# A change to a kernel

A Trainium2 kernel in Tile. Each change is traced through the code before it is run; then its result is given, and at the end why.

## The inputs

From the reference program:

~~~python
D_MODEL = 2048
BATCH = 1
SEQ = 256
DEPTH = 1
ATTN_HEADS = 8
ATTN_HEAD_DIM = 128
MOBA_BLOCK = 256
MOBA_TOPK = 3
MOBA_Q_CHUNK = 64
REL_BUCKETS = 32
REL_MAX_DIST = 128
RET_HEADS = 8
RET_KEY_DIM = 128
RET_VAL_DIM = 256
RET_CHUNK = 128
ROPE_BASE = 10000.0
FFN_DIM = 5632
CONV_WIDTH = 3
EPS = 1e-6
ATTN_WIDTH = ATTN_HEADS * ATTN_HEAD_DIM
RET_QK_WIDTH = RET_HEADS * RET_KEY_DIM
RET_V_WIDTH = RET_HEADS * RET_VAL_DIM
IN_SPLITS = (ATTN_WIDTH, ATTN_WIDTH, ATTN_WIDTH, RET_QK_WIDTH, RET_QK_WIDTH,
             RET_V_WIDTH, RET_V_WIDTH, D_MODEL, D_MODEL)
IN_WIDTH = sum(IN_SPLITS)
N_MOD = 6
kernel_name = "hybrid_moba_retention_block"
_drawn_inputs = setup_inputs
def setup_inputs(seed: int = 0) -> dict:
    key = jax.random.key(seed)
    ks = jax.random.split(key, 18)
    f32 = jnp.float32
    L = DEPTH
    def nrm(k, shape, scale):
        return jax.random.normal(k, shape, f32) * scale
    return {
        "x": nrm(ks[0], (BATCH, SEQ, D_MODEL), 1.0),
        "c": nrm(ks[1], (BATCH, D_MODEL), 1.0),
        "w_ada": nrm(ks[2], (L, D_MODEL, N_MOD * D_MODEL), D_MODEL ** -0.5),
        "b_ada": nrm(ks[3], (L, N_MOD * D_MODEL), 0.01),
        "norm1_g": 1.0 + nrm(ks[4], (L, D_MODEL), 0.02),
        "w_in": nrm(ks[5], (L, D_MODEL, IN_WIDTH), D_MODEL ** -0.5),
        "q_norm_g": 1.0 + nrm(ks[6], (L, ATTN_HEAD_DIM), 0.02),
        "k_norm_g": 1.0 + nrm(ks[7], (L, ATTN_HEAD_DIM), 0.02),
        "rel_bias": nrm(ks[8], (REL_BUCKETS, ATTN_HEADS), 0.3),
        "ret_norm_g": 1.0 + nrm(ks[9], (L, RET_V_WIDTH), 0.02),
        "w_attn_br": nrm(ks[10], (L, ATTN_WIDTH, D_MODEL), ATTN_WIDTH ** -0.5),
        "w_ret_br": nrm(ks[11], (L, RET_V_WIDTH, D_MODEL), RET_V_WIDTH ** -0.5),
        "w_o": nrm(ks[12], (L, D_MODEL, D_MODEL), D_MODEL ** -0.5),
        "norm2_g": 1.0 + nrm(ks[13], (L, D_MODEL), 0.02),
        "w_up": nrm(ks[14], (L, D_MODEL, 2 * FFN_DIM), D_MODEL ** -0.5),
        "conv_w": nrm(ks[15], (L, CONV_WIDTH, 2 * FFN_DIM), CONV_WIDTH ** -0.5),
        "conv_b": nrm(ks[16], (L, 2 * FFN_DIM), 0.01),
        "w_down": nrm(ks[17], (L, FFN_DIM, D_MODEL), FFN_DIM ** -0.5),
    }
def setup_inputs(seed=0):
    import zlib
    import numpy as np
    out = dict(_drawn_inputs(seed))
    spreads = {}
    factors = {'b_ada': 3.424,
     'norm1_g': 5.321,
     'q_norm_g': 8.0,
     'k_norm_g': 8.0,
     'rel_bias': 10.779,
     'ret_norm_g': 8.0,
     'norm2_g': 14.28,
     'conv_b': 33.289}
    for name, (base, spread) in spreads.items():
        noise = np.random.default_rng([zlib.crc32(name.encode()), seed]).standard_normal(out[name].shape)
        drawn = base * np.exp(spread * noise) if base else spread * noise
        out[name] = __import__('jax').numpy.asarray(drawn.astype(out[name].dtype))
    for name, factor in factors.items():
        out[name] = (out[name] * factor).astype(out[name].dtype)
    return out
~~~

## The kernel

This version passes the check below.

~~~python
import math
from contextlib import ExitStack
import numpy as np
import concourse.bass as bass
import concourse.tile as tile
from concourse import mybir
from concourse.masks import make_identity
from concourse._compat import with_exitstack
F32 = mybir.dt.float32
F32R = mybir.dt.float32r
AF = mybir.ActivationFunctionType
ALU = mybir.AluOpType
AX = mybir.AxisListType
P = 128
D = 2048
S = 256
KC = D // P
HEADS = 8
FFN = 5632
FT = FFN // P
NADA = 6 * D // P
EPS = 1e-6
NG = 6
NB = 512
STEPS = ((0, 3), (3, 6), (6, 11))
K2 = STEPS[-1][1]
ADA_FIRST = 0.75
ADA_RATE = 0.46
ADA_LAST = 0.38
SIDE_AHEAD = 150
FH = FT // 2
MASKED = -1e30
C_BADA = 0
C_G1 = C_BADA + NADA
C_G2 = C_G1 + KC
C_GR = C_G2 + KC
C_CW = C_GR + KC
C_CB = C_CW + 2 * FT * 3
C_GQ = C_CB + 2 * FT
C_GK = C_GQ + 1
N_SMALL = C_GK + 1
class Side:
    def __init__(self, tc, width):
        self.tc = tc
        self.width, self.active, self.queue = width, [], []
        self.paced, self.rate, self.due = None, 0.0, 0.0
    def add(self, gen):
        self.queue.append(gen)
    def pace(self, gen, rate):
        self.paced, self.rate, self.due = gen, rate, 0.0
    def until(self, done):
        while self.paced is not None and not done():
            if next(self.paced, self) is self:
                self.paced = None
    def pump(self, n=1.0):
        while len(self.active) < self.width and self.queue:
            self.active.append([self.queue.pop(0), 0])
        for e in list(self.active):
            e[1] -= n
            if e[1] <= 0:
                with self.tc.high_priority(offset=SIDE_AHEAD):
                    e[1] = next(e[0], None)
                if e[1] is None:
                    self.active.remove(e)
        self.due += self.rate * n
        while self.paced is not None and self.due >= 1:
            self.due -= 1
            next(self.paced, None)
    def drain(self):
        while self.active or self.queue:
            self.pump()
@with_exitstack
def block_kernel(ctx, tc, a, out):
    nc = tc.nc
    cpool = ctx.enter_context(tc.tile_pool(name="cpool", bufs=1))
    upool = ctx.enter_context(tc.tile_pool(name="upool", bufs=46))
    wpool = ctx.enter_context(tc.tile_pool(name="wpool", bufs=4))
    tpool = ctx.enter_context(tc.tile_pool(name="tpool", bufs=6))
    spool = ctx.enter_context(tc.tile_pool(name="spool", bufs=12))
    psum = ctx.enter_context(tc.tile_pool(name="psum", bufs=8, space=bass.MemoryType.PSUM))
    dpool = ctx.enter_context(tc.tile_pool(name="dpool", bufs=1, space=bass.MemoryType.DRAM))
    side = Side(tc, 2)
    def unit(name, dt=F32, shape=(P, 2, S)):
        return upool.tile(list(shape), dt, tag="u", name=name)
    def tmp(name, shape=(P, S), dt=F32):
        return tpool.tile(list(shape), dt, tag="t", name=name)
    def small(name, w):
        return spool.tile([P, w], F32, tag="s", name=name)
    def bank(name):
        return psum.tile([P, 512], F32, tag="ps", name=name)
    c4 = tmp("c4", (4, 512))
    nc.sync.dma_start(c4, a["c"].rearrange("o (p n) -> (o p) n", p=4))
    sm = cpool.tile([P, N_SMALL], F32, name="sm")
    nc.scalar.dma_start(sm[:, :C_CW], a["small"][:, :C_CW])
    xT = cpool.tile([P, KC, S], F32, tag="x", name="xT")
    for q in range(4):
        nc.sync.dma_start(xT[:, 4 * q:4 * q + 4, :], a["xT"][:, 4 * q:4 * q + 4, :])
    ones = cpool.tile([P, P], F32, name="ones")
    nc.vector.memset(ones, 1.0)
    ident = cpool.tile([P, P], F32, name="ident")
    make_identity(nc, ident)
    eps = cpool.tile([P, 1], F32, name="eps")
    nc.vector.memset(eps, EPS)
    parts = cpool.tile([P, NADA, 2], F32, name="parts")
    mod = cpool.tile([P, NADA], F32, name="mod")
    def split(hi, lo, src):
        nc.scalar.copy(hi, src)
        nc.vector.tensor_tensor(lo, src, hi.bitcast(F32), op=ALU.subtract)
    def row_selectors(name, rows, first, n):
        t = tmp(name, (rows, n, P), F32R)
        nc.scalar.copy(t, ident[:rows, first:first + n].unsqueeze(2).to_broadcast([rows, n, P]))
        return t
    warm = small("warm", 1)
    nc.scalar.activation(warm, eps, AF.Silu)
    crow = cpool.tile([P, D], F32, name="crow")
    sel4 = row_selectors("sel4", 4, 0, 4)
    c4h = tmp("c4h", (4, 512), F32R)
    c4l = tmp("c4l", (4, 512), F32R)
    split(c4h, c4l, c4)
    for q in range(4):
        ps = bank(f"c_{q}")
        nc.tensor.matmul(ps, sel4[:, q], c4h, start=True, stop=False)
        nc.tensor.matmul(ps, sel4[:, q], c4l, start=False, stop=True)
        nc.scalar.activation(crow[:, q * 512:(q + 1) * 512], ps, AF.Silu)
    def chunk(dram, c0, w):
        return dram[c0 * P:(c0 + w) * P].rearrange("(p c) -> p c", p=P)
    def load_split(src, w, name):
        raw = wpool.tile([P, 1024], F32, tag="raw", name=f"raw_{name}", bufs=9)
        nc.sync.dma_start(raw[:, :w], src)
        hi = wpool.tile([P, 1024], F32R, tag="hi", name=f"hi_{name}")
        lo = wpool.tile([P, 1024], F32R, tag="lo", name=f"lo_{name}")
        split(hi[:, :w], lo[:, :w], raw[:, :w])
        return hi, lo
    def ada(jt, pin=False):
        for h in range(2):
            t = wpool.tile([P, 1024], F32, tag="raw", name=f"ada_{jt}_{h}", bufs=9)
            nc.sync.dma_start(t, a["w_ada"][jt, h])
            ins = nc.vector.scalar_tensor_tensor(t, t, 1.0, crow[:, h * 1024:(h + 1) * 1024],
                                                 op0=ALU.mult, op1=ALU.mult, accum_out=parts[:, jt, h:h + 1])
            if pin:
                tc.keep_in_program_order(ins)
            yield
    def mods_of(eng, j0, n):
        m = mod[:, j0:j0 + n]
        eng.tensor_tensor(m, parts[:, j0:j0 + n, 0], parts[:, j0:j0 + n, 1], op=ALU.add)
        eng.tensor_tensor(m, m, sm[:, C_BADA + j0:C_BADA + j0 + n], op=ALU.add)
    def scales_of(eng, j0, n, g_col):
        m = mod[:, j0:j0 + n]
        eng.tensor_scalar_add(m, m, 1.0)
        eng.tensor_tensor(m, m, sm[:, g_col:g_col + n], op=ALU.mult)
    def tok(act, part, t):
        return act[part][:, t * P:(t + 1) * P]
    def row_chunk(ps, hi, lo, acts, k0, n, m):
        def one(t, k, part, w, first, last):
            nc.tensor.matmul(ps[t], tok(acts[k0 + k], part, t), w[:, k * NB:(k + 1) * NB], start=first, stop=last)
        order = []
        if k0 + m == n:
            for t in range(2):
                order += [(t, k, part, hi) for k in range(m) for part in range(2)] + [(t, k, 0, lo) for k in range(m)]
        else:
            order += [(t, k, part, hi) for k in range(m) for t in range(2) for part in range(2)]
            order += [(t, k, 0, lo) for k in range(m) for t in range(2)]
        for i, (t, k, part, w) in enumerate(order):
            left = [o for o in order[i + 1:] if o[0] == t]
            one(t, k, part, w, k0 + k == 0 and part == 0 and w is hi, k0 + m == n and not left)
    def row_block(dram, acts, name):
        ps = [bank(f"{name}_{t}") for t in range(2)]
        n = len(acts)
        for k0 in range(0, n, 2):
            m = min(2, n - k0)
            hi, lo = load_split(chunk(dram, k0 * NB, m * NB), m * NB, f"{name}_{k0}")
            row_chunk(ps, hi, lo, acts, k0, n, m)
            side.pump(m / 2)
        return ps
    def rstd_of(dst, src, scale):
        nc.scalar.activation(dst, src, AF.Sqrt, bias=eps[:dst.shape[0]], scale=scale)
        nc.vector.reciprocal(dst, dst)
    sums = []
    for q in range(8):
        sq = tmp(f"sq1_{q}", (P, 2, S))
        xq = xT[:, 2 * q:2 * q + 2, :]
        if q == 7:
            nc.vector.tensor_tensor(sq, xq, xq, op=ALU.mult)
        else:
            nc.scalar.activation(sq, xq, AF.Square)
        if q > 1:
            nc.vector.tensor_tensor(sq, sq, sums.pop(0), op=ALU.add)
        sums.append(sq)
    nc.vector.tensor_tensor(sums[1], sums[0], sums[1], op=ALU.add)
    nc.scalar.activation(warm, crow[:, D - 1:], AF.Sqrt, bias=eps, scale=0.0)
    stat = bank("stat1")
    for k in range(2):
        nc.tensor.matmul(stat[:, :S], ones, sums[1][:, k, :], start=(k == 0), stop=(k == 1))
    rstd = cpool.tile([P, S], F32, name="rstd")
    h1 = []
    def norm_tile(k):
        eng = nc.vector if k < 2 else nc.gpsimd
        mods_of(eng, KC + k, 1)
        mods_of(eng, k, 1)
        scales_of(eng, KC + k, 1, C_G1 + k)
        t = tmp(f"ht_{k}")
        eng.tensor_tensor(t, xT[:, k, :], rstd, op=ALU.mult)
        nc.scalar.activation(t, t, AF.Identity, bias=mod[:, k:k + 1], scale=mod[:, KC + k:KC + k + 1])
        h = unit(f"h1_{k}", F32R)
        split(h[:, 0], h[:, 1], t)
        return h[:, 0], h[:, 1]
    def modulated():
        for k in range(KC):
            yield from ada(KC + k, pin=(k == 0))
            yield from ada(k, pin=(k == 0))
            h1.append(norm_tile(k))
    side.pace(modulated(), ADA_FIRST)
    for _ in range(2):
        next(side.paced)
    rstd_of(rstd, stat[:, :S], 1.0 / D)
    acc = [[None, None] for _ in range(2 * NG)]
    for step, (ka, kb) in enumerate(STEPS):
        for g in range(NG):
            banks = [[bank(f"g{step}_{g}_{j}_{t}") for t in range(2)] for j in range(2)]
            for k in range(ka, kb):
                side.until(lambda: len(h1) > k)
                hi, lo = load_split(a["w_g"][k, g], 1024, f"g_{g}_{k}")
                for part, w in ((0, hi), (1, hi), (0, lo)):
                    for t in range(2):
                        for j in range(2):
                            nc.tensor.matmul(banks[j][t], tok(h1[k], part, t), w[:, j * NB:(j + 1) * NB],
                                             start=(k == ka and part == 0 and w is hi),
                                             stop=(k == kb - 1 and w is lo))
                side.pump()
            for j in range(2):
                for t in range(2):
                    n = 2 * g + j
                    if step == 0:
                        acc[n][t] = unit(f"acc_{n}_{t}", shape=(P, NB))
                        nc.scalar.copy(acc[n][t], banks[j][t])
                    elif j == 0:
                        e = tmp(f"ev{step}_{n}_{t}", (P, NB))
                        nc.scalar.copy(e, banks[j][t])
                        nc.gpsimd.tensor_tensor(acc[n][t], acc[n][t], e, op=ALU.add)
                    else:
                        nc.vector.tensor_tensor(acc[n][t], banks[j][t], acc[n][t], op=ALU.add)
    side.until(lambda: len(h1) == KC)
    mods = [2 * KC]
    def rest_of_mod():
        for jt in range(2 * KC, 6 * KC):
            yield from ada(jt, pin=True)
            if jt % KC == KC - 1:
                j0 = jt + 1 - KC
                mods_of(nc.gpsimd, j0, KC)
                if j0 == 4 * KC:
                    scales_of(nc.gpsimd, j0, KC, C_G2)
            mods[0] = jt + 1
    def finish_block(n):
        ps = row_block(a["w_pair"][n], h1[K2:], f"fp_{n}")
        for t in range(2):
            nc.vector.tensor_tensor(acc[n][t], ps[t], acc[n][t], op=ALU.add)
        return acc[n]
    x2 = cpool.tile([P, 2, D], F32, tag="x", name="x2")
    cosT = cpool.tile([P, 2, P // 2], F32, name="cosT")
    sinT = cpool.tile([P, 2, P], F32, name="sinT")
    for dst, src in ((sm[:, C_CW:], a["small"][:, C_CW:]), (cosT.rearrange("p t d -> p (t d)"), a["cos"]),
                     (sinT.rearrange("p t d -> p (t d)"), a["sin"]), (x2[:, 0], a["x"][0]), (x2[:, 1], a["x"][1])):
        nc.gpsimd.tensor_copy(dst[:, :1], acc[0][0][:, :1])
        nc.sync.dma_start(dst, src)
    def heads_of(n, name, scale=None):
        us = []
        for i in range(2):
            pt = bank(f"{name}_t{n}_{i}")
            for j in range(2):
                for t in range(2):
                    s = slice((2 * i + j) * P, (2 * i + j + 1) * P)
                    nc.tensor.transpose(pt[:, (2 * j + t) * P:(2 * j + t + 1) * P], acc[n][t][:, s], ident)
            u = unit(f"{name}_{n}_{i}", shape=(P, NB))
            if scale is None:
                nc.scalar.copy(u, pt)
            else:
                nc.scalar.activation(u, pt, AF.Copy, scale=scale)
            us.append(u)
        return us
    heads = 2 * HEADS
    ssq1 = cpool.tile([P, 2, heads], F32, name="ssq1")
    gg = cpool.tile([P, 1], F32, name="gg")
    qT, kT = [None] * 4, [None] * 4
    def query_heads(n):
        for t in range(2):
            sq = tmp(f"qksq_{n}_{t}", (P, NB))
            nc.scalar.activation(sq, acc[n][t], AF.Square)
            nc.vector.tensor_reduce(ssq1[:, t, 4 * n:4 * n + 4], sq.rearrange("p (h d) -> p h d", d=P), axis=AX.X,
                                    op=ALU.add)
        yield 1
        if n < 2:
            qT[2 * n:2 * n + 2] = heads_of(n, "q")
            yield 1
    def key_scales():
        rstd_of(ssq1.rearrange("p t h -> p (t h)"), ssq1.rearrange("p t h -> p (t h)"), 1.0 / P)
        nc.vector.scalar_tensor_tensor(gg, sm[:, C_GQ:C_GQ + 1], P ** -0.5, sm[:, C_GK:C_GK + 1],
                                       op0=ALU.mult, op1=ALU.mult)
        for n in range(2, 4):
            for t in range(2):
                k = acc[n][t].rearrange("p (h d) -> p h d", d=P)
                nc.gpsimd.tensor_tensor(k, k, ssq1[:, t, 4 * n:4 * n + 4].unsqueeze(2).to_broadcast([P, 4, P]),
                                        op=ALU.mult)
        yield 3
        for n in range(2, 4):
            kT[2 * n - 4:2 * n - 2] = heads_of(n, "k", gg)
            yield 1
    for n in range(4):
        finish_block(n)
        side.add(query_heads(n))
    side.drain()
    rel = cpool.tile([32, HEADS], F32, name="rel")
    nc.sync.dma_start(rel, a["rel_bias"])
    onehot = tmp("onehot", (32, 383))
    nc.sync.dma_start(onehot, a["onehot"])
    maskrow = tmp("maskrow", (HEADS, 383))
    nc.sync.dma_start(maskrow, a["maskrow"])
    bdram = dpool.tile([HEADS, 383], F32, name="bdram")
    def bias_rows():
        psr = bank("psr")
        nc.tensor.matmul(psr[:HEADS, :383], rel, onehot, start=True, stop=True)
        brow = tmp("brow", (HEADS, 383))
        nc.vector.tensor_tensor(brow, psr[:HEADS, :383], maskrow, op=ALU.add)
        nc.sync.dma_start(bdram, brow)
        yield 1
    def bias_of(h):
        t = tmp(f"brev_{h}", (P, S))
        row = bdram[h:h + 1, :]
        nc.sync.dma_start(t, bass.AP(tensor=row.tensor, offset=row.offset, ap=[[1, P], [1, S]]))
        u = cpool.tile([P, 384], F32, tag="bd", name=f"bias_{h}", bufs=3)
        nc.gpsimd.tensor_copy(u[:, P:], t[:, ::-1])
        nc.gpsimd.tensor_copy(u[:, :P], t[:, P - 1::-1])
        return u
    def value_block(dram, name):
        ps = row_block(dram, h1, name)
        us = [unit(f"{name}_u{i}") for i in range(2)]
        for t in range(2):
            for i in range(2):
                nc.scalar.copy(us[i][:, t, :], ps[t][:, i * S:(i + 1) * S])
        return us
    side.add(bias_rows())
    side.add(key_scales())
    side.pace(rest_of_mod(), ADA_RATE)
    va = []
    for b in range(2):
        va += value_block(a["w_va"][b], f"va{b}")
    side.drain()
    yaT = [None] * HEADS
    biases = {}
    def attention(h):
        bias = biases.pop(h)
        if h + 2 < HEADS:
            biases[h + 2] = bias_of(h + 2)
        ps = bank(f"sc_{h}")
        q, k = (u[h // 2][:, (h % 2) * S:(h % 2 + 1) * S] for u in (qT, kT))
        nc.tensor.matmul(ps[:, 0:P], q[:, 0:P], k[:, 0:P], start=True, stop=True)
        nc.tensor.matmul(ps[:, P:384], q[:, P:S], k, start=True, stop=True)
        lg = tmp(f"lg_{h}", (P, 384))
        mx = small(f"mx_{h}", 2)
        sums = small(f"sums_{h}", 2)
        spans = (slice(0, P), slice(P, 384))
        for t, s in enumerate(spans):
            nc.vector.scalar_tensor_tensor(lg[:, s], ps[:, s], ssq1[:, t, h:h + 1], bias[:, s],
                                           op0=ALU.mult, op1=ALU.add)
            nc.vector.tensor_reduce(mx[:, t:t + 1], lg[:, s], axis=AX.X, op=ALU.max, negate=True)
            nc.scalar.activation(lg[:, s], lg[:, s], AF.Exp, bias=mx[:, t:t + 1], accum_out=sums[:, t:t + 1])
        rs = small(f"rsum_{h}", 2)
        nc.vector.reciprocal(rs, sums)
        for t, s in enumerate(spans):
            nc.gpsimd.tensor_scalar_mul(lg[:, s], lg[:, s], rs[:, t:t + 1])
        yield 6
        pt = bank(f"pt_{h}")
        for i in range(3):
            nc.tensor.transpose(pt[:, i * P:(i + 1) * P], lg[:, i * P:(i + 1) * P], ident)
        pts = tmp(f"pts_{h}", (P, 384))
        nc.scalar.copy(pts, pt[:, :384])
        yield 2
        v = va[h // 2]
        hs = slice((h % 2) * P, (h % 2 + 1) * P)
        po = bank(f"po_{h}")
        nc.tensor.matmul(po[:, :S], v[:, 0, hs], pts[:, 0:S], start=True, stop=False)
        nc.tensor.matmul(po[:, P:S], v[:, 1, hs], pts[:, S:384], start=False, stop=True)
        y = unit(f"yaT_{h}", F32R)
        split(y[:, 0], y[:, 1], po[:, :S])
        yaT[h] = (y[:, 0], y[:, 1])
        yield 1
    for h in range(2):
        biases[h] = bias_of(h)
    for h in range(HEADS):
        side.add(attention(h))
    turned = Side(tc, 1)
    qrT, krT = [None] * 4, [None] * 4
    def rotated(n):
        for t in range(2):
            x = acc[n][t]
            xs = x.rearrange("p (h s d) -> p h s d", s=2, d=P // 2)
            x8 = x.rearrange("p (a d) -> p a d", d=P // 2)
            sw = tmp(f"sw_{n}_{t}", (P, 4, 2, P // 2))
            sn = sinT[:, t].rearrange("p (s d) -> p s d", s=2)
            for s in range(2):
                nc.gpsimd.tensor_tensor(sw[:, :, s], xs[:, :, 1 - s], sn[:, s].unsqueeze(1).to_broadcast([P, 4, P // 2]),
                                        op=ALU.mult)
            nc.gpsimd.tensor_tensor(x8, x8, cosT[:, t].unsqueeze(1).to_broadcast([P, 8, P // 2]), op=ALU.mult)
            nc.gpsimd.tensor_tensor(x8, x8, sw.rearrange("p h s d -> p (h s) d"), op=ALU.add)
        yield 6
        dst = qrT if n < 6 else krT
        dst[2 * (n % 2):2 * (n % 2) + 2] = heads_of(n, "r")
        yield 1
    side.width = 3
    for n in range(4, 8):
        finish_block(n)
        side.queue.insert(0, rotated(n))
    for n in range(8, 12):
        for u in finish_block(n):
            nc.scalar.activation(u, u, AF.Silu)
    yrT = [None] * KC
    decays = {}
    def decay_of(h):
        t = cpool.tile([P, 384], F32, tag="bd", name=f"dec_{h}", bufs=3)
        nc.sync.dma_start(t, a["decay"][h])
        return t
    def retention(h, v):
        if h == 0:
            decays[0] = decay_of(0)
        dec = decays.pop(h)
        if h + 1 < HEADS:
            decays[h + 1] = decay_of(h + 1)
        q, k = (u[h // 2][:, (h % 2) * S:(h % 2 + 1) * S] for u in (qrT, krT))
        sg = [u[:, (h % 2) * S:(h % 2 + 1) * S] for u in acc[8 + h // 2]]
        ps = bank(f"rs_{h}")
        nc.tensor.matmul(ps[:, 0:S], k[:, 0:P], q, start=True, stop=True)
        nc.tensor.matmul(ps[:, S:384], k[:, P:S], q[:, P:S], start=True, stop=True)
        st = tmp(f"st_{h}", (P, 384))
        nc.vector.tensor_tensor(st, ps[:, :384], dec, op=ALU.mult)
        yield 1
        py = bank(f"py_{h}")
        nc.tensor.matmul(py[:, 0:S], st[:, 0:P], v[:, 0], start=True, stop=True)
        nc.tensor.matmul(py[:, S:512], st[:, P:S], v[:, 0], start=True, stop=False)
        nc.tensor.matmul(py[:, S:512], st[:, S:384], v[:, 1], start=False, stop=True)
        mv = small(f"mv_{h}", 4)
        yn = tmp(f"yn_{h}", (P, 2, S))
        for t in range(2):
            bs = small(f"bs_{h}_{t}", 6)
            nc.vector.bn_stats(bs, py[:, t * S:(t + 1) * S])
            nc.vector.bn_aggr(mv[:, 2 * t:2 * t + 2], bs)
            nc.vector.scalar_tensor_tensor(yn[:, t], py[:, t * S:(t + 1) * S], mv[:, 2 * t:2 * t + 1], sg[t],
                                           op0=ALU.subtract, op1=ALU.mult)
        rs = small(f"rrs_{h}", 2)
        nc.scalar.activation(rs, mv.rearrange("p (t s) -> p t s", s=2)[:, :, 1], AF.Sqrt, bias=eps)
        nc.vector.reciprocal(rs, rs)
        for t in range(2):
            nc.scalar.activation(yn[:, t], yn[:, t], AF.Copy, scale=rs[:, t:t + 1])
        yield 3
        pt = bank(f"rpt_{h}")
        for e in range(2):
            for t in range(2):
                nc.tensor.transpose(pt[:, (2 * e + t) * P:(2 * e + t + 1) * P], yn[:, t, e * P:(e + 1) * P], ident)
        for e in range(2):
            p = pt[:, e * S:(e + 1) * S]
            g = sm[:, C_GR + 2 * h + e:C_GR + 2 * h + e + 1]
            y = unit(f"yrT_{h}_{e}", F32R)
            nc.scalar.activation(y[:, 0], p, AF.Copy, scale=g)
            nc.vector.scalar_tensor_tensor(y[:, 1], p, g, y[:, 0].bitcast(F32), op0=ALU.mult, op1=ALU.subtract)
            yrT[2 * h + e] = (y[:, 0], y[:, 1])
        yield 1
    side.width = 2
    for b in range(4):
        vr = value_block(a["w_vr"][b], f"vr{b}")
        for i in range(2):
            side.add(retention(2 * b + i, vr[i]))
    merged = []
    for n in range(4):
        ya = row_block(a["w_attn_br"][n], yaT, f"ya_{n}")
        ga = row_block(a["w_col"][n], h1, f"ga_{n}")
        ms = []
        for t in range(2):
            sg = tmp(f"sga_{n}_{t}", (P, NB))
            nc.scalar.activation(sg, ga[t], AF.Sigmoid)
            m = unit(f"m_{n}_{t}", shape=(P, NB))
            nc.vector.tensor_tensor(m, ya[t], sg, op=ALU.mult)
            ms.append(m)
        merged.append(ms)
    side.drain()
    def pair_bank(name, us, i):
        pt = bank(name)
        for j in range(2):
            for t in range(2):
                s = slice((2 * i + j) * P, (2 * i + j + 1) * P)
                nc.tensor.transpose(pt[:, (2 * j + t) * P:(2 * j + t + 1) * P], us[t][:, s], ident)
        return pt
    def pair_acts(name, src):
        hi, lo = (unit(f"{name}_{w}", F32R, (P, NB)) for w in "hl")
        split(hi, lo, src)
        return [(hi[:, j * S:(j + 1) * S], lo[:, j * S:(j + 1) * S]) for j in range(2)]
    mT = [None] * KC
    def turn_merged(n):
        yield 1
        for i in range(2):
            mT[4 * n + 2 * i:4 * n + 2 * i + 2] = pair_acts(f"mT_{n}_{i}", pair_bank(f"mt_{n}_{i}", merged[n], i))
        yield 1
    for n in range(4):
        yr = row_block(a["w_ret_br"][n], yrT, f"yr_{n}")
        gb = row_block(a["w_col"][4 + n], h1, f"gb_{n}")
        for t in range(2):
            sg = tmp(f"sgb_{n}_{t}", (P, NB))
            nc.scalar.activation(sg, gb[t], AF.Sigmoid)
            nc.vector.tensor_tensor(sg, yr[t], sg, op=ALU.mult)
            nc.vector.tensor_tensor(merged[n][t], sg, merged[n][t], op=ALU.add)
        side.add(turn_merged(n))
    side.drain()
    gdram = [dpool.tile([KC, P], F32, name=f"gdram_{i}") for i in range(2)]
    def gate_rows(i, j0):
        pt = bank(f"grow_{i}")
        nc.tensor.transpose(pt[:KC, :P], mod[:, j0:j0 + KC], ident)
        r = tmp(f"grow_{i}", (KC, P))
        nc.scalar.copy(r, pt[:KC, :P])
        nc.sync.dma_start(gdram[i], r)
        us = []
        for b in range(4):
            u = unit(f"gate{i}_{b}", shape=(P, NB))
            src = gdram[i][4 * b:4 * b + 1, :]
            nc.sync.dma_start(u, bass.AP(tensor=src.tensor, offset=src.offset, ap=[[0, P], [1, NB]]))
            us.append(u)
        return us
    side.until(lambda: mods[0] >= 3 * KC)
    gate1 = gate_rows(0, 2 * KC)
    ssq2 = small("ssq2", 8)
    nc.scalar.activation(warm, sg[:, :1], AF.Sqrt, bias=eps, scale=0.0)
    for n in range(4):
        o = row_block(a["w_o"][n], mT, f"o_{n}")
        for t in range(2):
            xn = x2[:, t, n * NB:(n + 1) * NB]
            y = tmp(f"og_{n}_{t}", (P, NB))
            nc.vector.tensor_tensor(y, o[t], gate1[n], op=ALU.mult)
            nc.vector.tensor_tensor(xn, xn, y, op=ALU.add)
            nc.scalar.activation(y, xn, AF.Square, accum_out=ssq2[:, 4 * t + n:4 * t + n + 1])
    side.until(lambda: mods[0] >= 5 * KC)
    rstd2 = small("rstd2", 2)
    nc.vector.tensor_reduce(rstd2, ssq2.rearrange("p (t n) -> p t n", n=4), axis=AX.X, op=ALU.add)
    rstd_of(rstd2, rstd2, 1.0 / D)
    h2 = []
    for n in range(4):
        xs = []
        for t in range(2):
            y = tmp(f"xn_{n}_{t}", (P, NB))
            nc.vector.tensor_scalar_mul(y, x2[:, t, n * NB:(n + 1) * NB], rstd2[:, t:t + 1])
            xs.append(y)
        for i in range(2):
            pt = pair_bank(f"xt_{n}_{i}", xs, i)
            y = tmp(f"ht2_{n}_{i}", (P, NB))
            for j in range(2):
                k = 4 * n + 2 * i + j
                nc.scalar.activation(y[:, j * S:(j + 1) * S], pt[:, j * S:(j + 1) * S], AF.Identity,
                                     bias=mod[:, 3 * KC + k:3 * KC + k + 1], scale=mod[:, 4 * KC + k:4 * KC + k + 1])
            h2 += pair_acts(f"h2_{n}_{i}", y)
    side.rate = ADA_LAST
    def hidden(b, us, gT):
        cvs = []
        for i in range(2):
            pt = pair_bank(f"ut_{b}_{i}", us, i)
            cv = tmp(f"cv_{b}_{i}", (P, 2, S))
            for j in range(2):
                n = i * FT + 2 * b + j
                p = pt[:, j * S:(j + 1) * S]
                w = [sm[:, C_CW + 3 * n + q:C_CW + 3 * n + q + 1] for q in range(3)]
                nc.scalar.activation(cv[:, j], p, AF.Identity, bias=sm[:, C_CB + n:C_CB + n + 1], scale=w[2])
                nc.vector.scalar_tensor_tensor(cv[:, j, 1:], p[:, :S - 1], w[1], cv[:, j, 1:], op0=ALU.mult, op1=ALU.add)
                nc.vector.scalar_tensor_tensor(cv[:, j, 2:], p[:, :S - 2], w[0], cv[:, j, 2:], op0=ALU.mult, op1=ALU.add)
            cvs.append(cv)
        yield 1
        nc.scalar.activation(cvs[1], cvs[1], AF.Silu)
        nc.gpsimd.tensor_tensor(cvs[0], cvs[0], cvs[1], op=ALU.mult)
        yield 1
        gT += pair_acts(f"gT_{b}", cvs[0].rearrange("p a t -> p (a t)"))
        yield 1
    side.width = 3
    gate2 = None
    for half in range(2):
        gT = []
        for b in range(half * FH // 2, half * FH // 2 + FH // 2):
            ps = row_block(a["w_up"][b], h2, f"up_{b}")
            us = []
            for t in range(2):
                u = tmp(f"u_{b}_{t}", (P, NB))
                nc.scalar.copy(u, ps[t])
                us.append(u)
            side.add(hidden(b, us, gT))
        side.drain()
        if half == 0:
            side.until(lambda: mods[0] == 6 * KC)
            gate2 = gate_rows(1, 5 * KC)
        for n in range(4):
            o = row_block(a["w_down"][half, n], gT, f"dn_{half}_{n}")
            for t in range(2):
                xn = x2[:, t, n * NB:(n + 1) * NB]
                y = tmp(f"dg_{half}_{n}_{t}", (P, NB))
                nc.vector.tensor_tensor(y, o[t], gate2[n], op=ALU.mult)
                if half == 0:
                    nc.gpsimd.tensor_tensor(xn, xn, y, op=ALU.add)
                else:
                    nc.vector.tensor_tensor(y, xn, y, op=ALU.add)
                    nc.scalar.dma_start(out[t * P:(t + 1) * P, n * NB:(n + 1) * NB], y)
def _tables():
    f32 = np.float32
    half = P // 2
    freqs = np.power(f32(10000.0), -np.arange(half, dtype=f32) / f32(half)).astype(f32)
    ang = np.arange(S, dtype=f32)[:, None] * freqs[None, :]
    cos, sin = np.cos(ang).astype(f32), np.sin(ang).astype(f32)
    gamma = np.log1p(-np.power(2.0, -5.0 - np.arange(HEADS)))
    diff = np.arange(S)[None, :] - np.arange(P)[:, None]
    dec = np.where(diff >= 0, np.exp(gamma[:, None, None] * np.maximum(diff, 0)), 0.0) * P ** -0.5
    dec = np.concatenate([dec, dec[:, :, :P]], axis=2)
    dist = np.arange(383) - 127
    n = np.maximum(dist, 0)
    nf = np.maximum(n, 1).astype(f32)
    large = 16 + (np.log(nf / f32(16)) / f32(math.log(8.0)) * f32(16)).astype(np.int32)
    bucket = np.where(n < 16, n, np.minimum(large, 31))
    onehot = (np.arange(32)[:, None] == bucket[None, :]) & (dist >= 0)[None, :]
    mask = np.broadcast_to(np.where(dist >= 0, 0.0, MASKED), (HEADS, 383))
    return {
        "cos": _halves(cos),
        "sin": _halves(np.concatenate([-sin, sin], axis=1)),
        "decay": np.ascontiguousarray(dec.astype(f32)),
        "onehot": np.ascontiguousarray(onehot.astype(f32)),
        "maskrow": np.ascontiguousarray(mask.astype(f32)),
    }
def _halves(v):
    return np.ascontiguousarray(v.reshape(2, P, -1).transpose(1, 0, 2).reshape(P, -1).astype(np.float32))
def _chunks(w):
    n, k, c = w.shape
    w = w.reshape(n, k // P, P, c).transpose(0, 2, 1, 3).reshape(n, P, -1)
    cuts = range(0, w.shape[2], 1024)
    return np.ascontiguousarray(np.concatenate([w[:, :, i:i + 1024].reshape(n, -1) for i in cuts], axis=1))
def _tiles(w, width):
    k, n = w.shape
    return w.reshape(k, n // width, width).transpose(1, 0, 2)
def _cols(v):
    return np.asarray(v).reshape(-1, P).T
def kernel(x, c, w_ada, b_ada, norm1_g, w_in, q_norm_g, k_norm_g, rel_bias, ret_norm_g, w_attn_br, w_ret_br,
           w_o, norm2_g, w_up, conv_w, conv_b, w_down):
    import concourse.bacc as bacc
    from concourse.bass_utils import run_bass_kernel_spmd
    (x, c, w_ada, b_ada, norm1_g, w_in, q_norm_g, k_norm_g, rel_bias, ret_norm_g, w_attn_br, w_ret_br, w_o,
     norm2_g, w_up, conv_w, conv_b, w_down) = (np.asarray(v) for v in (
         x, c, w_ada, b_ada, norm1_g, w_in, q_norm_g, k_norm_g, rel_bias, ret_norm_g, w_attn_br, w_ret_br, w_o,
         norm2_g, w_up, conv_w, conv_b, w_down))
    wi = w_in[0]
    wg = np.concatenate([wi[:, 0:2048], wi[:, 3072:5120], wi[:, 7168:9216]], axis=1)
    arrays = {
        "xT": np.ascontiguousarray(x[0].T.reshape(KC, P, S).transpose(1, 0, 2)),
        "x": np.ascontiguousarray(x[0].reshape(2, P, D)),
        "c": np.ascontiguousarray(c),
        "small": np.ascontiguousarray(np.concatenate([
            _cols(b_ada[0]), _cols(norm1_g[0]), _cols(norm2_g[0]), _cols(ret_norm_g[0]),
            conv_w[0].reshape(3, 2 * FT, P).transpose(2, 1, 0).reshape(P, -1), _cols(conv_b[0]),
            _cols(q_norm_g[0]), _cols(k_norm_g[0])], axis=1)),
        "w_ada": np.ascontiguousarray(
            w_ada[0].T.reshape(NADA, P, 2, 1024).transpose(0, 2, 1, 3)),
        "w_g": np.ascontiguousarray(wg[:K2 * P].reshape(K2, P, NG, 1024).transpose(0, 2, 1, 3)),
        "w_pair": _chunks(_tiles(wg[K2 * P:], NB)),
        "w_va": _chunks(_tiles(wi[:, 2048:3072], NB)),
        "w_vr": _chunks(_tiles(wi[:, 5120:7168], NB)),
        "w_col": _chunks(_tiles(wi[:, 9216:], NB)),
        "rel_bias": np.ascontiguousarray(rel_bias),
        "w_attn_br": _chunks(_tiles(w_attn_br[0], NB)),
        "w_ret_br": _chunks(_tiles(w_ret_br[0], NB)),
        "w_o": _chunks(_tiles(w_o[0], NB)),
        "w_up": _chunks(w_up[0].reshape(D, 2, FT // 2, 2 * P).transpose(2, 0, 1, 3).reshape(FT // 2, D, NB)),
        "w_down": np.stack([_chunks(_tiles(w_down[0][i * FH * P:(i + 1) * FH * P], NB)) for i in range(2)]),
        **_tables(),
    }
    nc = bacc.Bacc("TRN2", target_bir_lowering=False, num_devices=1)
    aps = {n: nc.dram_tensor(f"in_{n}", v.shape, mybir.dt.from_np(v.dtype), kind="ExternalInput").ap()
           for n, v in arrays.items()}
    out = nc.dram_tensor("out", (S, D), F32, kind="ExternalOutput").ap()
    with tile.TileContext(nc, schedule_with_timeline_sim=True) as tc:
        block_kernel(tc, aps, out)
    r = run_bass_kernel_spmd(nc, [{f"in_{n}": v for n, v in arrays.items()}], core_ids=[0])
    return np.ascontiguousarray(r.results[0]["out"])[None]
~~~

## The check

Each version is built for the chip and then run in the instruction-level simulator with its race detector on. The run must end, and the outputs must be finite and agree with the reference within bounds. A version can fail by a data race, a semaphore race, a deadlock, NaN or inf, wrong values, a read of memory that it has not written, or a refusal by the build. The simulator fills memory that was never written with NaN and refuses most reads of bytes that still belong to an earlier tile. Tile gives a tile its slot at its first write; tiles of one tag take their slots in the order in which the code first writes them, while other ready work may be reordered; a deadlock over slots is found when the kernel is built. The race detector takes semaphore waits and drains, with what follows from them, as order. Queue order serves between TensorE's matmuls and transposes, except in the row-tile case below; on another engine it does not order a compute instruction's write after an earlier compute instruction's read, whatever the distance. It also counts as data races, when nothing orders them, two engines on one PSUM bank and 32-partition quadrant, reads included; two matmuls from different row tiles of one tiling mode into one bank and quadrant; and two Pool instructions in which different Q7 cores both read or both write the same 16 partitions, the cores being counted from each operand's start partition. A wait on an engine's compute instruction covers its earlier compute instructions. Most reads of SBUF or PSUM bytes last written under another tensor's name are refused, padding included.

## Change 1, to the kernel above

~~~diff
--- before.py
+++ after.py
@@ -24,6 +24,7 @@
 NB = 512
 STEPS = ((0, 3), (3, 6), (6, 11))
 K2 = STEPS[-1][1]
+PLAIN = 2
 ADA_FIRST = 0.75
 ADA_RATE = 0.46
 ADA_LAST = 0.38
@@ -92,17 +93,18 @@
     nc.sync.dma_start(c4, a["c"].rearrange("o (p n) -> (o p) n", p=4))
     sm = cpool.tile([P, N_SMALL], F32, name="sm")
     nc.scalar.dma_start(sm[:, :C_CW], a["small"][:, :C_CW])
-    xT = cpool.tile([P, KC, S], F32, tag="x", name="xT")
-    for q in range(4):
-        nc.sync.dma_start(xT[:, 4 * q:4 * q + 4, :], a["xT"][:, 4 * q:4 * q + 4, :])
-    ones = cpool.tile([P, P], F32, name="ones")
-    nc.vector.memset(ones, 1.0)
+    x2 = cpool.tile([P, 2, D], F32, tag="x", name="x2")
+    for t in range(2):
+        for q in range(2):
+            nc.sync.dma_start(x2[:, t, q * 1024:(q + 1) * 1024], a["x"][t, :, q * 1024:(q + 1) * 1024])
     ident = cpool.tile([P, P], F32, name="ident")
     make_identity(nc, ident)
     eps = cpool.tile([P, 1], F32, name="eps")
     nc.vector.memset(eps, EPS)
     parts = cpool.tile([P, NADA, 2], F32, name="parts")
     mod = cpool.tile([P, NADA], F32, name="mod")
+    for j0 in (KC, 4 * KC):
+        nc.gpsimd.tensor_scalar_add(sm[:, C_BADA + j0:C_BADA + j0 + KC], sm[:, C_BADA + j0:C_BADA + j0 + KC], 1.0)
     def split(hi, lo, src):
         nc.scalar.copy(hi, src)
         nc.vector.tensor_tensor(lo, src, hi.bitcast(F32), op=ALU.subtract)
@@ -124,30 +126,28 @@
         nc.scalar.activation(crow[:, q * 512:(q + 1) * 512], ps, AF.Silu)
     def chunk(dram, c0, w):
         return dram[c0 * P:(c0 + w) * P].rearrange("(p c) -> p c", p=P)
-    def load_split(src, w, name):
+    def load(src, w, name):
         raw = wpool.tile([P, 1024], F32, tag="raw", name=f"raw_{name}", bufs=9)
         nc.sync.dma_start(raw[:, :w], src)
+        return raw
+    def load_split(src, w, name):
+        raw = load(src, w, name)
         hi = wpool.tile([P, 1024], F32R, tag="hi", name=f"hi_{name}")
         lo = wpool.tile([P, 1024], F32R, tag="lo", name=f"lo_{name}")
         split(hi[:, :w], lo[:, :w], raw[:, :w])
         return hi, lo
-    def ada(jt, pin=False):
+    def ada(jt):
         for h in range(2):
             t = wpool.tile([P, 1024], F32, tag="raw", name=f"ada_{jt}_{h}", bufs=9)
             nc.sync.dma_start(t, a["w_ada"][jt, h])
-            ins = nc.vector.scalar_tensor_tensor(t, t, 1.0, crow[:, h * 1024:(h + 1) * 1024],
-                                                 op0=ALU.mult, op1=ALU.mult, accum_out=parts[:, jt, h:h + 1])
-            if pin:
-                tc.keep_in_program_order(ins)
+            tc.keep_in_program_order(nc.vector.scalar_tensor_tensor(
+                t, t, 1.0, crow[:, h * 1024:(h + 1) * 1024], op0=ALU.mult, op1=ALU.mult,
+                accum_out=parts[:, jt, h:h + 1]))
             yield
     def mods_of(eng, j0, n):
         m = mod[:, j0:j0 + n]
         eng.tensor_tensor(m, parts[:, j0:j0 + n, 0], parts[:, j0:j0 + n, 1], op=ALU.add)
         eng.tensor_tensor(m, m, sm[:, C_BADA + j0:C_BADA + j0 + n], op=ALU.add)
-    def scales_of(eng, j0, n, g_col):
-        m = mod[:, j0:j0 + n]
-        eng.tensor_scalar_add(m, m, 1.0)
-        eng.tensor_tensor(m, m, sm[:, g_col:g_col + n], op=ALU.mult)
     def tok(act, part, t):
         return act[part][:, t * P:(t + 1) * P]
     def row_chunk(ps, hi, lo, acts, k0, n, m):
@@ -175,91 +175,122 @@
     def rstd_of(dst, src, scale):
         nc.scalar.activation(dst, src, AF.Sqrt, bias=eps[:dst.shape[0]], scale=scale)
         nc.vector.reciprocal(dst, dst)
-    sums = []
-    for q in range(8):
-        sq = tmp(f"sq1_{q}", (P, 2, S))
-        xq = xT[:, 2 * q:2 * q + 2, :]
-        if q == 7:
-            nc.vector.tensor_tensor(sq, xq, xq, op=ALU.mult)
-        else:
-            nc.scalar.activation(sq, xq, AF.Square)
-        if q > 1:
-            nc.vector.tensor_tensor(sq, sq, sums.pop(0), op=ALU.add)
-        sums.append(sq)
-    nc.vector.tensor_tensor(sums[1], sums[0], sums[1], op=ALU.add)
+    ssq0 = small("ssq0", 8)
+    for t in range(2):
+        for q in range(4):
+            sq = tmp(f"sq1_{t}_{q}", (P, NB))
+            xq = x2[:, t, q * NB:(q + 1) * NB]
+            at = ssq0[:, 4 * t + q:4 * t + q + 1]
+            if t == 0:
+                nc.scalar.activation(sq, xq, AF.Square, accum_out=at)
+            else:
+                nc.vector.scalar_tensor_tensor(sq, xq, 1.0, xq, op0=ALU.mult, op1=ALU.mult, accum_out=at)
     nc.scalar.activation(warm, crow[:, D - 1:], AF.Sqrt, bias=eps, scale=0.0)
-    stat = bank("stat1")
-    for k in range(2):
-        nc.tensor.matmul(stat[:, :S], ones, sums[1][:, k, :], start=(k == 0), stop=(k == 1))
-    rstd = cpool.tile([P, S], F32, name="rstd")
     h1 = []
+    turned = []
+    plain = unit("h1_plain")
+    mod6 = mod.rearrange("p (i k) -> p i k", k=KC)
+    parts6 = parts.rearrange("p (i k) h -> p i k h", k=KC)
+    bada6 = sm[:, C_BADA:C_BADA + NADA].rearrange("p (i k) -> p i k", k=KC)
     def norm_tile(k):
-        eng = nc.vector if k < 2 else nc.gpsimd
-        mods_of(eng, KC + k, 1)
-        mods_of(eng, k, 1)
-        scales_of(eng, KC + k, 1, C_G1 + k)
-        t = tmp(f"ht_{k}")
-        eng.tensor_tensor(t, xT[:, k, :], rstd, op=ALU.mult)
-        nc.scalar.activation(t, t, AF.Identity, bias=mod[:, k:k + 1], scale=mod[:, KC + k:KC + k + 1])
+        m = mod6[:, 0:2, k]
+        pin = tc.keep_in_program_order
+        pin(nc.vector.tensor_tensor(m, parts6[:, 0:2, k, 0], parts6[:, 0:2, k, 1], op=ALU.add))
+        pin(nc.vector.tensor_tensor(m, m, bada6[:, 0:2, k], op=ALU.add))
+        scale = mod6[:, 1, k:k + 1]
+        pin(nc.vector.tensor_tensor(scale, scale, sm[:, C_G1 + k:C_G1 + k + 1], op=ALU.mult))
+        t = plain[:, k] if k < PLAIN else tmp(f"ht_{k}")
+        nc.scalar.activation(t, turned[k // 2][:, k % 2 * S:(k % 2 + 1) * S], AF.Identity,
+                             bias=mod6[:, 0, k:k + 1], scale=mod6[:, 1, k:k + 1])
         h = unit(f"h1_{k}", F32R)
         split(h[:, 0], h[:, 1], t)
         return h[:, 0], h[:, 1]
     def modulated():
         for k in range(KC):
-            yield from ada(KC + k, pin=(k == 0))
-            yield from ada(k, pin=(k == 0))
+            yield from ada(KC + k)
+            yield from ada(k)
             h1.append(norm_tile(k))
+            if k % 4 == 1 and k < 13:
+                turn_x(k // 4 + 1)
     side.pace(modulated(), ADA_FIRST)
     for _ in range(2):
         next(side.paced)
-    rstd_of(rstd, stat[:, :S], 1.0 / D)
-    acc = [[None, None] for _ in range(2 * NG)]
-    for step, (ka, kb) in enumerate(STEPS):
-        for g in range(NG):
-            banks = [[bank(f"g{step}_{g}_{j}_{t}") for t in range(2)] for j in range(2)]
-            for k in range(ka, kb):
-                side.until(lambda: len(h1) > k)
-                hi, lo = load_split(a["w_g"][k, g], 1024, f"g_{g}_{k}")
-                for part, w in ((0, hi), (1, hi), (0, lo)):
-                    for t in range(2):
-                        for j in range(2):
-                            nc.tensor.matmul(banks[j][t], tok(h1[k], part, t), w[:, j * NB:(j + 1) * NB],
-                                             start=(k == ka and part == 0 and w is hi),
-                                             stop=(k == kb - 1 and w is lo))
-                side.pump()
+    rstd = small("rstd", 2)
+    nc.vector.tensor_reduce(rstd, ssq0.rearrange("p (t n) -> p t n", n=4), axis=AX.X, op=ALU.add)
+    rstd_of(rstd, rstd, 1.0 / D)
+    def turn_x(q):
+        xs = []
+        for t in range(2):
+            xs.append(tmp(f"xn1_{q}_{t}", (P, NB)))
+            nc.scalar.activation(xs[t], x2[:, t, q * NB:(q + 1) * NB], AF.Copy, scale=rstd[:, t:t + 1])
+        for i in range(2):
+            pt = bank(f"xn_t{q}_{i}")
             for j in range(2):
                 for t in range(2):
-                    n = 2 * g + j
-                    if step == 0:
-                        acc[n][t] = unit(f"acc_{n}_{t}", shape=(P, NB))
-                        nc.scalar.copy(acc[n][t], banks[j][t])
-                    elif j == 0:
-                        e = tmp(f"ev{step}_{n}_{t}", (P, NB))
-                        nc.scalar.copy(e, banks[j][t])
-                        nc.gpsimd.tensor_tensor(acc[n][t], acc[n][t], e, op=ALU.add)
-                    else:
-                        nc.vector.tensor_tensor(acc[n][t], banks[j][t], acc[n][t], op=ALU.add)
+                    s = slice((2 * i + j) * P, (2 * i + j + 1) * P)
+                    nc.tensor.transpose(pt[:, (2 * j + t) * P:(2 * j + t + 1) * P], xs[t][:, s], ident)
+            turned.append(unit(f"xnT_{q}_{i}", shape=(P, NB)))
+            nc.scalar.copy(turned[-1], pt)
+    turn_x(0)
+    acc = [[None, None] for _ in range(2 * NG)]
+    def g_chunk(banks, g, k, first, last):
+        side.until(lambda: len(h1) > k)
+        if k < PLAIN:
+            raw = load(a["w_g"][k, g], 1024, f"g_{g}_{k}")
+            for t in range(2):
+                for j in range(2):
+                    nc.tensor.matmul(banks[j][t], plain[:, k, t * P:(t + 1) * P], raw[:, j * NB:(j + 1) * NB],
+                                     start=first, stop=last)
+        else:
+            hi, lo = load_split(a["w_g"][k, g], 1024, f"g_{g}_{k}")
+            for part, w in ((0, hi), (1, hi), (0, lo)):
+                for t in range(2):
+                    for j in range(2):
+                        nc.tensor.matmul(banks[j][t], tok(h1[k], part, t), w[:, j * NB:(j + 1) * NB],
+                                         start=(first and part == 0 and w is hi), stop=(last and w is lo))
+        side.pump()
+    def g_out(step, g, banks):
+        for j in range(2):
+            for t in range(2):
+                n = 2 * g + j
+                if step == 0:
+                    acc[n][t] = unit(f"acc_{n}_{t}", shape=(P, NB))
+                    nc.scalar.copy(acc[n][t], banks[j][t])
+                elif j == 0:
+                    e = tmp(f"ev{step}_{n}_{t}", (P, NB))
+                    nc.scalar.copy(e, banks[j][t])
+                    nc.gpsimd.tensor_tensor(acc[n][t], acc[n][t], e, op=ALU.add)
+                else:
+                    nc.vector.tensor_tensor(acc[n][t], banks[j][t], acc[n][t], op=ALU.add)
+    for step, (ka, kb) in enumerate(STEPS):
+        for gs in ((0, 1), (2,), (3,), (4,), (5,)) if step == 0 else tuple((g,) for g in range(NG)):
+            banks = {g: [[bank(f"g{step}_{g}_{j}_{t}") for t in range(2)] for j in range(2)] for g in gs}
+            for k in range(ka, kb):
+                for g in gs:
+                    g_chunk(banks[g], g, k, k == ka, k == kb - 1)
+                    if k == kb - 1:
+                        g_out(step, g, banks[g])
     side.until(lambda: len(h1) == KC)
     mods = [2 * KC]
     def rest_of_mod():
         for jt in range(2 * KC, 6 * KC):
-            yield from ada(jt, pin=True)
+            yield from ada(jt)
             if jt % KC == KC - 1:
                 j0 = jt + 1 - KC
                 mods_of(nc.gpsimd, j0, KC)
                 if j0 == 4 * KC:
-                    scales_of(nc.gpsimd, j0, KC, C_G2)
+                    m = mod[:, j0:j0 + KC]
+                    nc.gpsimd.tensor_tensor(m, m, sm[:, C_G2:C_G2 + KC], op=ALU.mult)
             mods[0] = jt + 1
     def finish_block(n):
         ps = row_block(a["w_pair"][n], h1[K2:], f"fp_{n}")
         for t in range(2):
             nc.vector.tensor_tensor(acc[n][t], ps[t], acc[n][t], op=ALU.add)
         return acc[n]
-    x2 = cpool.tile([P, 2, D], F32, tag="x", name="x2")
     cosT = cpool.tile([P, 2, P // 2], F32, name="cosT")
     sinT = cpool.tile([P, 2, P], F32, name="sinT")
     for dst, src in ((sm[:, C_CW:], a["small"][:, C_CW:]), (cosT.rearrange("p t d -> p (t d)"), a["cos"]),
-                     (sinT.rearrange("p t d -> p (t d)"), a["sin"]), (x2[:, 0], a["x"][0]), (x2[:, 1], a["x"][1])):
+                     (sinT.rearrange("p t d -> p (t d)"), a["sin"])):
         nc.gpsimd.tensor_copy(dst[:, :1], acc[0][0][:, :1])
         nc.sync.dma_start(dst, src)
     def heads_of(n, name, scale=None):
@@ -387,7 +418,6 @@
         biases[h] = bias_of(h)
     for h in range(HEADS):
         side.add(attention(h))
-    turned = Side(tc, 1)
     qrT, krT = [None] * 4, [None] * 4
     def rotated(n):
         for t in range(2):
@@ -646,7 +676,6 @@
     wi = w_in[0]
     wg = np.concatenate([wi[:, 0:2048], wi[:, 3072:5120], wi[:, 7168:9216]], axis=1)
     arrays = {
-        "xT": np.ascontiguousarray(x[0].T.reshape(KC, P, S).transpose(1, 0, 2)),
         "x": np.ascontiguousarray(x[0].reshape(2, P, D)),
         "c": np.ascontiguousarray(c),
         "small": np.ascontiguousarray(np.concatenate([
~~~

### Trace

1. The diff, in order.
 - `PLAIN = 2` is new.
 - `xT` and `ones` go. `x2` (tag "x") is now loaded at the start by four DMAs of [128, 1024].
 - GpSimd adds 1.0 in place to two 16-column parts of `sm` (b_ada columns 16..31 and 64..79).
 - `load` is split out of `load_split`. `ada` always pins. `scales_of` goes.
 - The sums of squares become row sums in `ssq0` (tag "s", 8 columns). The `stat1` bank goes, and `rstd` becomes a [128, 2] small.
 - `plain` is a new unit (tag "u"). `mod6`, `parts6`, `bada6` are views. `norm_tile` runs on VectorE and reads `turned`.
 - `turn_x(q)` is new: two tmps (tag "t"), two banks (tag "ps"), two units (tag "u").
 - `g_chunk` and `g_out` replace the loop body. Step 0 runs groups 0 and 1 together, with 8 banks.
 - `rest_of_mod` drops its plus one. The late `x2` load, the unused `turned = Side(tc, 1)` and the `xT` input go.

2. The x load. `a["x"][t, :, q*1024:(q+1)*1024]` covers t = 0, 1 and columns 0..2047, so all of `x2` is written under the name `x2` before `xq` is read. The later `xn` updates of `x2` come after the reads by `turn_x`, and Tile tracks them on that tile. No other line uses `ones` or `xT`. This closes.

3. The folded 1.0. `sm[:, :C_CW]` is loaded by the ScalarE-queue DMA, and the GpSimd add on the same tile depends on it. The scale becomes (parts + b_ada + 1) * g, as before, for j0 = 16 and j0 = 64. `C_BADA` is 0 and `C_CW` lies beyond those columns, so the later DMA to `sm[:, C_CW:]` does not touch them. The values agree.

4. The statistics. For t = 0, ScalarE Square with `accum_out=at` fills columns 0..3; for t = 1, VectorE fills columns 4..7. `tensor_reduce` over "p (t n)" with n = 4 gives [128, 2], one sum per token. Every column is written. `rstd_of` takes Sqrt with scale 1/D and bias eps, then the reciprocal. Normalising rows before the transpose matches the old multiplication by `rstd` along tokens.

5. `norm_tile` shapes. `mod6[:, 0:2, k]` is [128, 2] with a step of 16 and covers columns k and 16+k. `parts6[:, 0:2, k, 0]` has the same shape. `ada(KC + k)` and `ada(k)` have both been issued before `norm_tile(k)`, so both halves of `parts` are written. SBUF operands on VectorE are legal here. For k = 0 and 1 the result goes to `plain[:, k]`, for later k to a tmp.

6. Plain matmuls. `plain[:, k, t*P:(t+1)*P]` and `raw` are both F32, so each operand pair agrees in dtype. At k = 0, `start=first` opens each bank exactly once; k = 1 has neither flag; at k = 2 the split matmuls accumulate and `last and w is lo` closes. Each of the eight banks holds one group across its whole width, so no group's start clears another's bits. Arithmetic closes.

7. Pacing, by hand. Two `next(side.paced)` calls issue both halves of `ada(16)`. `turn_x(0)` then fills `turned[0]` and `turned[1]`, which serve k = 0..3. At g = 0, k = 0, `side.until(lambda: len(h1) > k)` takes three more steps: both halves of `ada(0)`, then `h1[0]` with the first half of `ada(17)`. Four banks of group 0 get their first write. `side.pump()` makes due 0.75, so nothing moves. At g = 1, k = 0, four banks of group 1 get their first write; due becomes 1.5 and one step issues the second half of `ada(17)`.

8. At g = 0, k = 1 the `until` call runs `ada(1)` twice, then `h1.append(norm_tile(1))`. In that same step `k % 4 == 1 and k < 13` holds, so `turn_x(1)` is emitted before any k = 1 matmul. Its banks `xn_t1_0` and `xn_t1_1` are the ninth and tenth live tiles of tag "ps", whose pool has `bufs=8`. All eight slots belong to groups 0 and 1; the banks of `c_q` and `turn_x(0)` had to be released for them already.

9. Question: can the transposes of `turn_x(1)` simply wait? A slot comes free only when `g_out(0, 0, banks[0])` has copied a bank, which follows the k = 2 matmuls of group 0. Those matmuls are not first writes of their banks, so they may be moved ahead of the transposes. By tag "ps" alone there is no cycle. `turned[1]`, which k = 2 reads, exists from `turn_x(0)`, so the data of `h1[2]` do not need `turn_x(1)` either.

10. The other tags on that path. The k = 2 matmuls need `h1[2]`, made by `h = unit(f"h1_{k}", F32R)` and first written in `split`. That is tag "u". `turn_x(1)` has `turned.append(unit(f"xnT_{q}_{i}", ...))`, also tag "u", first written by `nc.scalar.copy(turned[-1], pt)`. In code order `xnT_1_0` and `xnT_1_1` are written before `h1_2`, because `norm_tile(2)` runs four steps later in `modulated`. Tiles of one tag are first written in code order, whether or not free slots remain among the 46.

11. The chain closes on itself:
 - `h1_2` must follow the first write of `xnT_1_0`.
 - That copy needs the transposes into `xn_t1_0`.
 - Those need a bank of group 0 or 1.
 - Group 0's banks are released only after its k = 2 matmuls (group 1's likewise), which read `h1_2`.

 The trip counts of step 7 are fixed when the code is traced, so no schedule avoids this.

12. Question: could the pacing place `turn_x(1)` ahead of the bank writes? Before the first matmul only `h1[0]` is required, and five steps have been taken; `turn_x(1)` comes on the ninth. Group 1's first writes lie between. It cannot come earlier. Later calls, `turn_x(2)` after k = 5 and `turn_x(3)` after k = 9, fall where only one group's four banks are open, or two overlapping sets that drain, so they do not close a similar ring on their own.

13. Remaining places. The tag "t" tiles `xn1_1_0` and `xn1_1_1` hold two of six slots while they wait, leaving room for `ht_2`; this is not the obstacle. `rstd` keeps one of twelve "s" slots until `turn_x(3)`, before the attention smalls. The pinned VectorE instructions follow code order and add no cycle. The transposes' PSUM banks are copied by ScalarE under tracked dependencies, so no bank conflict appears.

14. Weighing. Values, shapes and initial writes hold. One fault is certain if code order of first writes within a tag is binding: eight step-0 banks held, `turn_x(1)` wanting a ninth, and `h1_2` queued behind `xnT_1_0` in tag "u". The build should find the slot deadlock while scheduling, before any simulation. The forecast is a deadlock.

Verdict before the run: it deadlocks (chance of passing: 10 in 100).

### Result

The version deadlocked.

~~~text
DeadlockException: Deadlock detected!
Tile xn_t1_0_223 (needed by I-224, InstMatmult from kernel.py::231) is waiting for a slot of tag 'ps' of pool 'psum' (bufs=8); all of that tag's slots are held by g0_0_0_0_167, g0_0_0_1_168, g0_0_1_0_169, g0_0_1_1_170, g0_1_0_0_171, g0_1_0_1_172, g0_1_1_0_173, g0_1_1_1_174.
Tile ada_4_1_450 (needed by I-451, InstDMACopy from kernel.py::142) is waiting for a slot of tag 'raw' of pool 'wpool' (bufs=9); all of that tag's slots are held by ada_19_0_269, ada_20_0_393, ada_20_1_402, raw_g_2_0_331, raw_g_2_1_340, raw_g_3_0_379, raw_g_3_1_396, raw_g_4_0_438, raw_g_4_1_444.
If the tiles on a line above must be live at the same time, raise bufs= for their tag or give some of them another tag.
  line 704, in kernel: with tile.TileContext(nc, schedule_with_timeline_sim=True) as tc:
~~~

## Trying a fix

Steps 8 and 11 found it: `xn_t1_0_223`, needed by I-224, waits on tag 'ps' with `bufs=8`, all held by `g0_0_*` and `g0_1_*`. The 'raw' line, `ada_4_1_450` with `bufs=9`, likely follows from that. The fix puts `turn_x(1)` ahead of those banks.

~~~diff
--- before.py
+++ after.py
@@ -211,5 +211,5 @@
             yield from ada(k)
             h1.append(norm_tile(k))
-            if k % 4 == 1 and k < 13:
+            if k in (5, 9):
                 turn_x(k // 4 + 1)
     side.pace(modulated(), ADA_FIRST)
@@ -233,4 +233,5 @@
             nc.scalar.copy(turned[-1], pt)
     turn_x(0)
+    turn_x(1)
     acc = [[None, None] for _ in range(2 * NG)]
     def g_chunk(banks, g, k, first, last):
~~~

`turn_x(1)` now gets its banks before group 0 opens, and `turned` keeps its order. `turn_x(2)` and `turn_x(3)` come with four banks open, so six of eight suffice in code order. In tag "u", 24 `acc`, 16 `h1`, `plain` and at most four `xnT` units fit 46. What remains is a value or race fault that the deadlock hid, such as F32 and F32R matmuls in one group; the reading finds none, so a pass is likely. Chance of passing: 86 in 100.

The patched version passed the check.

The run confirms that turning q = 1 before the groups open removes the deadlock, raw wait included, and that no later fault was hidden; it was not run on a chip. It does not test the "u" link by itself. The patch cures the fault. It gives up spreading `turn_x(1)` between the paced steps, while groups 0 and 1 stay paired. Opening them one at a time would also free banks, but undo that pairing.

## Why change 1 failed

The rule is the check's: tiles of one tag are first written in code order, and a slot comes free only after its holder's last use. A helper's tiles must therefore not need a slot whose release waits on work behind them in another tag. The message shows only the bank side; the "u" side follows from the code and that rule. The k = 2 matmuls of groups 0 and 1 read `h1_2`, and the copies in `g_out` that free their banks first write `acc` units. All of these tiles of tag "u" come after `xnT_1_0`. Before the change, step 0 opened one group's four banks at a time, and no transposes fell inside it.

On a chip. The build stops while the instructions are being ordered, so no program exists and nothing reaches a chip.

The trace in hindsight. Steps 7 to 11 decided it. Recounted: two initial steps, three for `h1[0]`, one from pacing and three for `h1[1]` make nine; `norm_tile(2)` comes on step thirteen, four later. The result answers the question of step 9: the transposes could not simply wait. Steps 9 and 11 left out that `g_out` copies each bank into an `acc` unit, a tile of tag "u" first written after `xnT_1_0` and `xnT_1_1`. So the copy that frees a bank is itself queued behind `turn_x(1)`, besides the matmuls that read `h1_2`. The message names no "u" tile; this link rests on the code and the rule of first writes. The patched version passes with the pins and the later calls unchanged, so step 12's view of `turn_x(2)` and `turn_x(3)` holds, and the pins close no cycle of their own; whether they added a link to the failing one is not settled. The trace named no second fault, and the run showed none.

To carry over. When a change opens more accumulation groups at once, count the PSUM slots they hold, then find every helper that a paced generator can emit before those groups are copied out. Check whether its tiles precede, within a shared tag, a tile that the groups still need or are copied into.
